# A change to a kernel

A Trainium2 kernel in Tile. Each change is traced through the code before it is run; then its result is given, and at the end why.

## The inputs

From the reference program:

~~~python
D_MODEL = 1024
BATCH = 1
SEQ = 512
DEPTH = 1
CHUNK = 64
D_BRANCH = D_MODEL // 2
D_CONV = D_BRANCH
CONV_WIDTH = 3
D_RWKV = D_BRANCH
RWKV_HEAD_DIM = 64
RWKV_HEADS = D_RWKV // RWKV_HEAD_DIM
DECAY_LORA = 64
AICL_LORA = 64
GATE_LORA = 128
MEM_LEN = 256
MEM_HEADS = 4
D_MEM = D_BRANCH
MEM_HEAD_DIM = D_MEM // MEM_HEADS
N_BRANCH = 3
D_IN_PROJ = 3 * D_CONV + 3 * D_RWKV + D_MEM
N_GROUPS = 8
EXPERTS_PER_GROUP = 8
N_EXPERTS = N_GROUPS * EXPERTS_PER_GROUP
TOP_K = 2
D_EXPERT = 512
ROUTE_BLOCK = 128
NORM_EPS = 1e-6
GN_EPS = 64e-5
kernel_name = "hybrid_conv_rwkv7_memxattn_hmoe_block"
~~~

The reference program's inputs, by name, type and shape:

~~~text
x: float32 [1, 512, 1024]
mem: float32 [1, 256, 1024]
g_mix: float32 [1, 1024]
g_mem: float32 [1, 1024]
w_in: float32 [1, 1024, 3584]
conv_w: float32 [1, 512, 3]
mu_rkv: float32 [1, 3, 512]
mu_wag: float32 [1, 3, 1024]
w_lora1: float32 [1, 1024, 64]
w_lora2: float32 [1, 64, 512]
w0: float32 [1, 512]
a_lora1: float32 [1, 1024, 64]
a_lora2: float32 [1, 64, 512]
a0: float32 [1, 512]
g_lora1: float32 [1, 1024, 128]
g_lora2: float32 [1, 128, 512]
k_k: float32 [1, 512]
k_a: float32 [1, 512]
r_k: float32 [1, 8, 64]
ln_x_w: float32 [1, 512]
ln_x_b: float32 [1, 512]
w_kv_mem: float32 [1, 1024, 1024]
w_branch: float32 [1, 3, 512, 1024]
w_gate: float32 [1, 1024, 3072]
b_gate: float32 [1, 3072]
w_o: float32 [1, 1024, 1024]
g_ffn: float32 [1, 1024]
w_router_group: float32 [1, 1024, 8]
b_router_group: float32 [1, 8]
w_router_expert: float32 [1, 1024, 64]
b_router_expert: float32 [1, 64]
w_exp_gate: float32 [1, 64, 1024, 512]
w_exp_up: float32 [1, 64, 1024, 512]
w_exp_down: float32 [1, 64, 512, 1024]
g_final: float32 [1024]
~~~

## The kernel

This version passes the check below. Parts that the changes do not touch are left out, as marked.

~~~python
from contextlib import ExitStack
from itertools import chain
import concourse.bass as bass
import concourse.tile as tile
from concourse import mybir
from concourse._compat import with_exitstack
F32 = mybir.dt.float32
F32R = mybir.dt.float32r
I32 = mybir.dt.int32
AF = mybir.ActivationFunctionType
OP = mybir.AluOpType
AX = mybir.AxisListType
BF = mybir.dt.bfloat16
PSUM = bass.MemoryType.PSUM
T, D, MEM = 512, 1024, 256
NT, ND = T // 128, D // 128
HD, C, NC = 64, 64, 8
DEC = 0.6065306597126334
EPS, GN_EPS = 1e-6, 64e-5
def _spans(widths):
    out, o = {}, 0
    for n, w in widths:
        out[n] = (o, o + w)
        o += w
    return out, o
_COLS = [("g_mix", 8), ("g_mem", 8), ("mu_wag", 24), ("conv_w", 12), ("mu_rkv", 12), ("w0", 4),
         ("a0", 4), ("k_k", 4), ("k_a", 4), ("r_k", 4), ("b_gate", 24), ("g_ffn", 8)]
# ... lines 28 to 34 stand in the diff
EV, OD = slice(0, 64), slice(64, 128)
@with_exitstack
def block_kernel(ctx, tc, I, out, dbg=None):
    nc = tc.nc
    const = ctx.enter_context(tc.tile_pool(name="const", bufs=1))
    pv = const.tile([128, NPV], F32, name="pv")
    nc.scalar.dma_start(pv, I["pv"])
    ident = const.tile([128, 128], F32, name="ident")
    nc.scalar.dma_start(ident, I["ident"])
    one = const.tile([128, 1], F32, name="one")
    nc.vector.memset(one, 1.0)
    def par(name, i=0, n=None):
        a, b = PV[name]
        return pv[:, a + i:(b if n is None else a + i + n)]
# ... lines 49 to 51 left out
    psum = ctx.enter_context(tc.tile_pool(name="psum", bufs=1, space=PSUM))
    pro = ctx.enter_context(ExitStack())
    keep = pro.enter_context(tc.tile_pool(name="keep", bufs=1))
    wpool = {"f": pro.enter_context(tc.tile_pool(name="wf", bufs=2))}
    def split(hi, lo, src):
        nc.scalar.activation(hi, src, AF.Copy)
        nc.vector.tensor_tensor(lo, src, f(hi), op=OP.subtract)
    def split_w(src, shape, tag="f"):
        wh = wpool[tag].tile([128] + shape, F32R, name="wh")
        wl = wpool[tag].tile([128] + shape, F32R, name="wl")
        nc.scalar.activation(wh, src, AF.Copy)
        cnt[0] += 1
        eng = nc.gpsimd if cnt[0] % 3 else nc.vector
        eng.tensor_tensor(wl, src, f(wh), op=OP.subtract)
        return wh, wl
    def mm3(ps, wh, wl, xh, xl, nk, first=True, last=True, skip=False):
        for k in range(nk):
# ... lines 69 to 83 stand in the diff
    keep2 = pro.enter_context(ExitStack())
    yk = keep2.enter_context(tc.tile_pool(name="yk", bufs=1))
    yr = [yk.tile([128, T], F32, name=f"yr{k}") for k in range(4)]
    hpool = pro.enter_context(ExitStack())
    wpool["r"] = hpool.enter_context(tc.tile_pool(name="wr", bufs=2))
    big = hpool.enter_context(tc.tile_pool(name="big", bufs=1))
    hh = big.tile([128, ND, T], F32R, name="hh")
    hl = big.tile([128, ND, T], F32R, name="hl")
    H1 = lambda k: hh[:, k]
    H2 = lambda k: hl[:, k]
    def norm_t(pool, src, n, g, th, tl):
        xs = pool.tile([128, n, D], F32, name="xs")
        ss = pool.tile([128, n], F32, name="ss")
        for t in range(n):
            nc.sync.dma_start(xs[:, t], src[t * 128:(t + 1) * 128])
        for t in range(n):
            junk = pool.tile([128, D], F32, name="junk")
            s = ss[:, t:t + 1]
            nc.scalar.activation(junk, xs[:, t], AF.Square, accum_out=s)
            nc.vector.tensor_scalar(s, s, 1.0 / D, EPS, op0=OP.mult, op1=OP.add)
            nc.vector.reciprocal(s, s)
            nc.scalar.activation(s, s, AF.Sqrt)
            nc.vector.tensor_scalar(xs[:, t], xs[:, t], s, None, op0=OP.mult)
        for k in range(ND):
            ps = psum.tile([128, n, 128], F32, name="pr", bufs=2)
            for t in range(n):
                nc.tensor.transpose(ps[:, t], xs[:, t, k * 128:(k + 1) * 128], ident)
            pf = ps.rearrange("p a b -> p (a b)")
            nc.scalar.activation(th[:, k], pf, AF.Copy, scale=par(g, k, 1))
            nc.vector.scalar_tensor_tensor(tl[:, k], pf, par(g, k, 1), f(th[:, k]), op0=OP.mult, op1=OP.subtract)
    with tc.tile_pool(name="xin", bufs=1) as xin:
        norm_t(xin, I["x"], NT, "g_mix", hh, hl)
    rw = hpool.enter_context(tc.tile_pool(name="rw", bufs=1))
    cst = rw.tile([128, NCC], F32, name="cst")
    nc.scalar.dma_start(cst, I["cst"])
    bones, mask_e, mask_o, strict, id2 = (cst[:, CC[n][0]:CC[n][1]] for n, _ in _CC)
    fil = hpool.enter_context(tc.tile_pool(name="fil", bufs=1))
    ym = [yk.tile([128, T], F32, name=f"ym{k}") for k in range(4)]
    with tc.tile_pool(name="att", bufs=1) as at:
        km = at.tile([128, 2, 4, MEM], F32R, name="km")
        vm = at.tile([128, 2, 2, 512], F32R, name="vm")
        with tc.tile_pool(name="mem", bufs=1) as mp:
            mh = mp.tile([128, ND, MEM], F32R, name="mh")
            ml = mp.tile([128, ND, MEM], F32R, name="ml")
            norm_t(mp, I["mem"], 2, "g_mem", mh, ml)
            for h in range(4):
                ps = acc_r("pr", MEM)
                dense(ps, I["w_k"][h], lambda k: mh[:, k], lambda k: ml[:, k], tag="r")
# ... lines 132 to 138 stand in the diff
                    ms = slice(m * 128, (m + 1) * 128)
                    nc.tensor.matmul(pvs[m], mh[:, k, ms], wh, start=k == 0, stop=False)
                    nc.tensor.matmul(pvs[m], mh[:, k, ms], wl, start=False, stop=False)
                    nc.tensor.matmul(pvs[m], ml[:, k, ms], wh, start=False, stop=k == ND - 1)
            for m in range(2):
                split(vm[:, 0, m], vm[:, 1, m], pvs[m])
        sc = 128.0 ** -0.5
        ah = at
        for h in range(4):
            q = ah.tile([128, 2, T], F32R, name="q", bufs=2)
            ps = acc_r("pr")
            dense(ps, I["w_in"][24 + h], H1, H2, tag="r")
# ... lines 151 to 153 left out
            for t2 in range(2):
                ps = psum.tile([128, 2, MEM], F32, name="pt", bufs=2)
                for i in range(2):
                    ts = slice((2 * t2 + i) * 128, (2 * t2 + i + 1) * 128)
# ... lines 158 to 160 left out
                nc.vector.tensor_reduce(s[:, 0], ps, axis=AX.X, op=OP.max)
                nc.vector.tensor_scalar(s[:, 0], s[:, 0], -sc, None, op0=OP.mult)
                for i in range(2):
                    nc.scalar.activation(P[:, 2 * t2 + i], ps[:, i], AF.Exp, scale=sc, bias=s[:, 0, i:i + 1],
# ... lines 165 to 169 left out
            for m in range(2):
                ps = acc_r("pr")
                for t in range(NT):
                    nc.tensor.transpose(ps[:, t * 128:(t + 1) * 128], P[:, t, m * 128:(m + 1) * 128], ident)
                split(PT[:, 0, m], PT[:, 1, m], ps)
            ps = acc_r("pr")
            hs = slice(h * 128, (h + 1) * 128)
            mm3(ps, lambda k: vm[:, 0, k, hs], lambda k: vm[:, 1, k, hs], lambda k: PT[:, 0, k], lambda k: PT[:, 1, k], 2)
            nc.scalar.activation(ym[h], ps, AF.Copy)
    tw = rw.tile([128, T], F32, name="tw")
    sgt = rw.tile([128, T], F32, name="sgt")
    w2 = rw.tile([128, 2, 512], F32, name="w2")
    nc.sync.dma_start(w2[0:64, 0], I["w_lora2"])
    nc.sync.dma_start(w2[64:128, 0], I["a_lora2"])
    nc.sync.dma_start(w2[:, 1], I["g_lora2"])
    with tc.tile_pool(name="lora", bufs=1) as lo:
        w1 = lo.tile([128, 8, 256], F32, name="w1")
        for nm, c0, n in (("w_lora1", 0, 64), ("a_lora1", 64, 64), ("g_lora1", 128, 128)):
            nc.sync.dma_start(w1[:, :, c0:c0 + n], I[nm].rearrange("(k p) c -> p k c", p=128))
        wq = lo.tile([128, 8, 256], F32, name="wq")
        mu = par("mu_wag").rearrange("p (i k) -> p i k", i=3)
        for i, (c0, n) in enumerate(((0, 64), (64, 64), (128, 128))):
            nc.vector.tensor_tensor(wq[:, :, c0:c0 + n], w1[:, :, c0:c0 + n],
                                    mu[:, i].unsqueeze(2).to_broadcast([128, 8, n]), op=OP.mult)
        nc.vector.tensor_tensor(w1, w1, wq, op=OP.subtract)
        for i in range(2):
            cs = slice(i * 128, (i + 1) * 128)
            ps = acc_r()
            dense_t(ps, wq[:, :, cs], H1, H2, tag="r")
            qs = lo.tile([128, 1 + T], F32, name="qs", bufs=2)
            nc.vector.memset(qs[:, 0:1], 0.0)
            nc.scalar.activation(qs[:, 1:], ps, AF.Copy)
            ps = acc_r()
            dense_t(ps, w1[:, :, cs], H1, H2, tag="r")
            if i == 0:
                nc.vector.tensor_tensor(tw, ps, qs[:, 0:T], op=OP.add)
                nc.scalar.activation(tw[0:64], tw[0:64], AF.Tanh)
            else:
                nc.vector.tensor_tensor(sgt, ps, qs[:, 0:T], op=OP.add)
                nc.scalar.activation(sgt, sgt, AF.Sigmoid)
    omu = rw.tile([128, 12], F32, name="omu")
    nc.vector.tensor_scalar(omu, par("mu_rkv"), -1.0, 1.0, op0=OP.mult, op1=OP.add)
    lnw = rw.tile([128, 4, HD], F32, name="lnw")
    lnb = rw.tile([128, 4, HD], F32, name="lnb")
    for nm, t in (("ln_x_w", lnw), ("ln_x_b", lnb)):
        v = I[nm].rearrange("o (q e j c) -> o q e j c", q=2, e=2, j=2)
        for e, rows in ((1, EV), (0, OD)):
            nc.scalar.dma_start(t[rows].rearrange("p (q j) c -> p q j c", q=2),
                                v[:, :, e].to_broadcast([64, 2, 2, HD]))
    def rwkv_pass(rp, ps_):
# ... lines 220 to 222 left out
        V = rp.tile([128, 2, 64 + T + 64], F32, name="V")
# ... lines 224 to 226 left out
        for j in range(2):
            p = 2 * ps_ + j
            def two(nm):
                t = rp.tile([128, 2, T], F32, name=nm, tag="b4", bufs=4)
                return t[:, 0], t[:, 1]
            r, kx = two("rk")
            for i, dst in ((1, kx), (0, r), (2, V[:, j, 64:64 + T])):
                ps = acc_r()
                dense(ps, I["w_in"][12 + 4 * i + p], H1, H2, tag="r")
                sh = rp.tile([128, 1 + T], F32, name="sh")
                nc.vector.memset(sh[:, 0:1], 0.0)
                nc.scalar.activation(sh[:, 1:], ps, AF.Copy, scale=par("mu_rkv", 4 * i + p, 1))
                nc.vector.scalar_tensor_tensor(dst, ps, omu[:, 4 * i + p:4 * i + p + 1], sh[:, 0:T],
                                               op0=OP.mult, op1=OP.add)
            sg, ai = two("sa")
# ... lines 242 to 251 left out
            for c in range(NC):
                cs = slice(c * C, c * C + C)
# ... lines 254 to 271 left out
            pb = psum.tile([128, NC], F32, name="pr", bufs=2)
# ... lines 273 to 288 left out
            for e, rows in ((0, EV), (1, OD)):
# ... lines 290 to 292 left out
                for c2 in range(NC // 2):
                    pt = psum.tile([128, 2, 256], F32, name="pt", bufs=2)
# ... lines 295 to 305 left out
        NB = 2 * NC
# ... lines 307 to 309 left out
        for b in range(4):
            rows = slice(32 * b, 32 * b + 32)
            o = (b % 2) * 32
            src = Uf[rows, :, o:o + 32].rearrange("s c t -> s t c")
# ... lines 314 to 329 left out
        for b in range(4):
            rows = slice(32 * b, 32 * b + 32)
# ... lines 332 to 338 left out
            pw = psum.tile([128, NB, 32], F32, name="pr", bufs=2)
# ... lines 340 to 342 left out
            pw = psum.tile([128, NB, 32], F32, name="pr", bufs=2)
# ... lines 344 to 350 left out
            pw = psum.tile([128, 2, 128], F32, name="pr", bufs=2)
# ... lines 352 to 363 left out
        for c in range(NC):
# ... lines 365 to 369 left out
            for e, rows, krows in HE:
                kr = slice(0, 128) if c else krows
                for j in range(2):
                    nc.tensor.matmul(pch[rows, 0, j], AR[kr, j, c, 3 * e], R[kr, j, e, 0], start=True, stop=True)
            nc.vector.tensor_copy(RH, pch[:, 0])
            for e, rows, _ in HE:
                for j in range(2):
                    nc.tensor.matmul(pch[rows, 1, j], Xt[rows, j * NC + c], RH[rows, j], start=True, stop=True)
            nc.vector.tensor_copy(R[EV, :, 0, 1], pch[EV, 1])
            nc.scalar.activation(R[OD, :, 1, 1], pch[OD, 1], AF.Copy)
            if c + 1 < NC:
                window(c + 1)
            for e, rows, _ in HE:
                for j in range(2):
                    o = pco[:, j] if e else pch[:, 2, j]
                    nc.tensor.matmul(o, E2[:, j, e, c], R[:, j, e, 1], start=True, stop=c == 0)
                    if c:
                        nc.tensor.matmul(o, AR[rows, j, c, 1:3].rearrange("p s t -> p (s t)"), R[rows, j, e, 0],
                                         start=False, stop=True)
            if c < NC - 1:
                nc.vector.tensor_copy(RV[c + 1][EV, :, 0, 0], pch[EV, 2])
                nc.scalar.activation(RV[c + 1][OD, :, 1, 0], pco[OD], AF.Copy)
            nc.vector.tensor_copy(Y[OD, c], pch[OD, 2])
            nc.scalar.activation(Y[EV, c], pco[EV], AF.Copy)
        st = rp.tile([128, 2, NC, 2], F32, name="st")
        Yq = rp.tile([128, NC, 2, HD], F32, name="Yq", tag="b4", bufs=4)
        bc = lambda a: a.unsqueeze(3).to_broadcast([128, NC, 2, HD])
        nc.vector.tensor_reduce(st[:, 0], Y, axis=AX.X, op=OP.add)
        nc.vector.tensor_scalar(st[:, 1], st[:, 0], 1.0 / HD, None, op0=OP.mult)
        nc.vector.tensor_tensor(Y, Y, bc(st[:, 1]), op=OP.subtract)
        nc.scalar.activation(Yq, Y, AF.Square)
        nc.vector.tensor_reduce(st[:, 0], Yq, axis=AX.X, op=OP.add)
        nc.vector.tensor_scalar(st[:, 1], st[:, 0], 1.0 / HD, GN_EPS, op0=OP.mult, op1=OP.add)
        nc.vector.reciprocal(st[:, 1], st[:, 1])
        nc.scalar.activation(st[:, 1], st[:, 1], AF.Sqrt)
        lw = lnw[:, 2 * ps_:2 * ps_ + 2].unsqueeze(1).to_broadcast([128, NC, 2, HD])
        lb = lnb[:, 2 * ps_:2 * ps_ + 2].unsqueeze(1).to_broadcast([128, NC, 2, HD])
        nc.gpsimd.tensor_tensor(bv, bv, lb, op=OP.add)
        nc.vector.tensor_tensor(Y, Y, bc(st[:, 1]), op=OP.mult)
        nc.vector.tensor_tensor(Y, Y, lw, op=OP.mult)
        nc.vector.tensor_tensor(Y, Y, bv, op=OP.add)
# ... lines 411 to 413 left out
        for i in range(2):
            m = 2 * ps_ + i
            ps = acc_r()
            ms = slice(i * 128, i * 128 + 128)
            mm3(ps, lambda k: g2h[:, ms], lambda k: g2l[:, ms], lambda k: sgh[:, 0], lambda k: sgh[:, 1], 1)
            nc.scalar.activation(yr[m], ps, AF.Copy)
        for half in range(2):
            ps = psum.tile([128, 4, 2, C], F32, name="pr", bufs=2)
            for c in range(4):
                nc.tensor.transpose(ps[:, c].rearrange("p e t -> p (e t)"),
                                    Y[:, half * 4 + c].rearrange("p j i -> p (j i)"), ident)
# ... lines 425 to 427 left out
    with tc.tile_pool(name="rp", bufs=1) as rp:
        rwkv_pass(rp, 0)
        rwkv_pass(rp, 1)
    def gate(n, m, dst):
        ps = acc_r("pf")
        dense(ps, I["w_gate"][8 * n + m], H1, H2)
        nc.scalar.activation(dst, ps, AF.Sigmoid, bias=par("b_gate", 8 * n + m, 1))
    def proj(n, m, yh, yl, g, first, eng=nc.gpsimd):
        ps = acc_r("pf")
        dense(ps, I["w_branch"][8 * n + m], lambda k: yh[k], lambda k: yl[k], 4)
        if first:
            nc.vector.tensor_tensor(z[m], ps, g, op=OP.mult)
        else:
            nc.vector.tensor_tensor(g, ps, g, op=OP.mult)
            eng.tensor_tensor(z[m], z[m], g, op=OP.add)
    def kept(nm, o, n=4, dt=F32R):
        return [keep.tile([128, T], dt, name=f"{nm}{k}", tag=f"y{o + k}") for k in range(n)]
    ych, ycl = kept("ych", 0), kept("ycl", 4)
    for ct in range(4):
        ps = acc_r("pf")
        dense(ps, I["w_in"][4 + ct], H1, H2)
        cu = fil.tile([128, T + 2], F32, name="cu")
        nc.vector.memset(cu[:, 0:2], 0.0)
        nc.scalar.activation(cu[:, 2:], ps, AF.Copy)
        ps = acc_r("pf")
        dense(ps, I["w_in"][8 + ct], H1, H2)
        nc.vector.tensor_tensor(cu[:, 2:], ps, cu[:, 2:], op=OP.mult)
        cv = fil.tile([128, T], F32, name="cv")
        nc.vector.tensor_scalar(cv, cu[:, 0:T], par("conv_w", ct, 1), None, op0=OP.mult)
        for i in (1, 2):
            nc.vector.scalar_tensor_tensor(cv, cu[:, i:i + T], par("conv_w", 4 * i + ct, 1), cv,
                                           op0=OP.mult, op1=OP.add)
        ps = acc_r("pf")
        dense(ps, I["w_in"][ct], H1, H2)
        nc.vector.tensor_tensor(cv, ps, cv, op=OP.mult)
        split(ych[ct], ycl[ct], cv)
    for m in range(ND):
        g = fil.tile([128, T], F32, name="g", bufs=2)
        gate(0, m, g)
        proj(0, m, ych, ycl, g, True)
    ymh, yml = kept("ymh", 0), kept("yml", 4)
    for k in range(4):
        split(ymh[k], yml[k], ym[k])
    for m in range(ND):
        g = fil.tile([128, T], F32, name="g", bufs=2)
        gate(2, m, g)
        proj(2, m, ymh, yml, g, False)
    G1 = kept("G1", 0, ND, F32)
    for m in range(ND):
# ... lines 477 to 502 stand in the diff
    def slot(shape):
        i = nload[0] % sum(RING)
        nload[0] += 1
        return ring[0 if i < RING[0] else 1 if i < RING[0] + RING[1] else 2].tile(shape, F32, name=f"w{i}")
    def wload(src, parts=1):
        w = slot([128, 4096])
        n = 4096 // parts
        ready.append(w)
        for i in range(parts):
            nc.sync.dma_start(w[:, i * n:i * n + n], src[:, i * n:i * n + n])
            yield
    def w_in_p(w, e):
        return w[e].rearrange("(p k) c -> p (k c)", p=128)
    def group_loads(g, parts=1):
        for n in ("w_exp_gate", "w_exp_up", "w_exp_down"):
            ld = [wload(w_in_p(I[n], 2 * g + a), parts) for a in range(2)]
            yield from zip(*ld) if g == NG - 1 else chain(*ld)
    def ahead(n):
# ... lines 521 to 533 stand in the diff
            yrl.append(yk.tile([128, T], F32R, name=f"yrl{k}", tag=f"yr{k - 1}"))
        yrh.append(yk.tile([128, T], F32R, name=f"yrh{k}", tag=f"ym{k}"))
        split(yrh[k], yrl[k], yr[k])
    for m in range(ND):
        proj(1, m, yrh, yrl, G1[m], False, nc.vector)
        if m:
            zl.append(keep.tile([128, T], F32R, name=f"zl{m}", tag=f"z{m - 1}"))
        zh += kept("zh", m, 1)
# ... lines 542 to 559 stand in the diff
        nc.scalar.activation(sq, ps, AF.Square)
        if m == 1:
            sr = tp.tile([128, 1], F32, name="sr", bufs=1)
            nc.scalar.activation(sr, sq[:, 0:1], AF.Sqrt)
        for t in range(NT):
            nc.tensor.matmul(lg[:, t, 0:72], x2t[:, t * 128:(t + 1) * 128], wr[:, m], start=m == 0 and t == 0,
                             stop=False, skip_group_check=True)
        if 0 < m < ND - 1:
            nc.gpsimd.tensor_tensor(sqs, sqs, sq, op=OP.add)
        if m >= ND - 2:
            s = sqs if m == ND - 2 else sq
            for t in range(NT):
                nc.tensor.matmul(lg[:, t, 72:73], s[:, t * 128:(t + 1) * 128], one, start=False,
                                 stop=m == ND - 1 and t == NT - 1, skip_group_check=True)
        pt = acc_r("pr")
# ... lines 575 to 595 stand in the diff
    nc.scalar.activation(rs, rs, AF.Sqrt)
    L = lp.tile([128, NT, 72], F32, name="L")
    for t in range(NT):
        V.scalar_tensor_tensor(L[:, t], lg[:, t, 0:72], rs[:, t:t + 1], rb, op0=OP.mult, op1=OP.add)
    def small(nm, *shape, dt=F32):
        return lp.tile([128] + list(shape), dt, name=nm)
    def last(a, n):
        return a.unsqueeze(len(a.shape)).to_broadcast(list(a.shape) + [n])
    dsc = desc.unsqueeze(1).to_broadcast([128, NT, 8])
    def argmax(nm, x):
        m = small(nm + "x", NT)
        V.tensor_reduce(m, x, axis=AX.X, op=OP.max)
        h = small(nm + "h", NT, 8)
        V.tensor_tensor(h, x, last(m, 8), op=OP.is_equal)
        V.tensor_tensor(h, h, dsc, op=OP.mult)
        i = small(nm + "i", NT)
        V.tensor_reduce(i, h, axis=AX.X, op=OP.max)
        V.tensor_tensor(h, h, last(i, 8), op=OP.is_equal)
# ... lines 614 to 616 left out
    pick = mo.tile([128, NT, 8, 8], F32, name="pick", tag="ht", bufs=2)
    V.tensor_tensor(pick, L[:, :, 8:72].rearrange("p t (g e) -> p t g e", e=8), last(og, 8), op=OP.mult)
    el = small("el", NT, 8)
    V.tensor_reduce(el, pick.rearrange("p t g e -> p t e g"), axis=AX.X, op=OP.add)
    m1, o1 = argmax("e1", el)
    el2 = small("el2", NT, 8)
    V.scalar_tensor_tensor(el2, o1, -3.0e38, el, op0=OP.mult, op1=OP.add)
    m2, o2 = argmax("e2", el2)
    O = small("O", 2, NT, 64, dt=BF)
    for i, o in enumerate((o1, o2)):
        V.tensor_tensor(O[:, i].rearrange("p t (g e) -> p t g e", e=8), last(og, 8),
                        o.unsqueeze(2).to_broadcast([128, NT, 8, 8]), op=OP.mult)
    A = small("A", NT, 64, dt=BF)
    V.tensor_tensor(A, O[:, 0], O[:, 1], op=OP.add)
    trib = small("trib", 128, dt=BF)
    nc.gpsimd.tensor_copy(trib, tri)
    oneb = small("oneb", 128, dt=BF)
    nc.gpsimd.memset(oneb, 1.0)
    pos = psum.tile([128, NT + 1, 64], F32, name="pos", tag="pco")
    for t in (NT, 0, 1, 2, 3):
        for u in range(min(t + 1, NT)):
            nc.tensor.matmul(pos[:, t], trib if u == t else oneb, A[:, u], start=u == 0, stop=u == min(t, NT - 1))
    comb = small("comb", 2, NT)
    eg = small("eg", NT, 8)
    V.tensor_tensor(eg, lg8, last(mg, 8), op=OP.subtract)
    nc.scalar.activation(eg, eg, AF.Exp)
    p2 = small("p2", NT)
    V.tensor_tensor(p2, m2, m1, op=OP.subtract)
    nc.scalar.activation(p2, p2, AF.Exp)
    sg_ = small("sgs", NT)
    V.tensor_reduce(sg_, eg, axis=AX.X, op=OP.add)
# ... lines 648 to 653 stand in the diff
    nc.gpsimd.memset(m64, -float(CAP))
    ge = small("ge", 64)
    V.tensor_scalar(ci, pos[:, NT], float(127 - CAP), None, op0=OP.add)
    V.tensor_scalar(nb[:, 1:], ci, -128, None, op0=OP.bitwise_and)
    V.tensor_tensor_scan(ge, m64.to_broadcast([128, 64]), nb[:, 0:64], float(NG * 128), OP.add, OP.add)
    pe = small("pe", NT, 64)
    V.tensor_tensor(pe, pos[:, 0:NT], e64.unsqueeze(1).to_broadcast([128, NT, 64]), op=OP.add)
    sv = small("sv", NT, 64)
# ... lines 662 to 732 stand in the diff
        nc.scalar.activation(o, acc[:, t], AF.Square, accum_out=s)
        nc.vector.tensor_scalar(s, s, 1.0 / D, EPS, op0=OP.mult, op1=OP.add)
        nc.vector.reciprocal(s, s)
        nc.scalar.activation(s, s, AF.Sqrt)
        if t < 1:
            nc.scalar.activation(o, acc[:, t], AF.Copy, scale=s)
            nc.gpsimd.tensor_tensor(o, o, gfin, op=OP.mult)
        for n in range(2):
            cs = slice(n * 512, n * 512 + 512)
# ... lines 742 to 749 stand in the diff
                for a, r in enumerate(rows):
                    nc.tensor.matmul(ps[r], xgt[:, k, r], w[a][:, k * 512:(k + 1) * 512],
                                     start=k == 0, stop=k == 7, skip_group_check=True)
# ... lines 753 to 767 stand in the diff
                for n in range(2):
                    nc.tensor.matmul(py[n][r], ht[:, k, r], wd[a][:, k * 1024 + n * 512:k * 1024 + n * 512 + 512],
                                     start=k == 0, stop=k == 3, skip_group_check=True)
        ys = []
        for n in range(2):
            yh = mo.tile([128, 512], F32R, name="yh", bufs=2)
            yl = mo.tile([128, 512], F32R, name="yl", bufs=2)
            nc.scalar.activation(yh, py[n], AF.Copy, scale=wcol)
            nc.vector.scalar_tensor_tensor(yl, py[n], wcol, f(yh), op0=OP.mult, op1=OP.subtract)
            ys.append((yh, yl))
        for t in range(NT):
            for n, (yh, yl) in enumerate(ys):
                pm = acc_r("pf")
                nc.tensor.matmul(pm, oh[:, t * 128:(t + 1) * 128], yh, start=True, stop=False)
                nc.tensor.matmul(pm, oh[:, t * 128:(t + 1) * 128], yl, start=False, stop=True)
                a = acc[:, t, n * 512:(n + 1) * 512]
# ... lines 784 to 822 stand in the diff
            V.tensor_tensor_scan(bs, one.to_broadcast([128, 65]), nb, 0.0, OP.mult, OP.add)
            V.tensor_scalar(bs, bs, 1.0 / 128, None, op0=OP.mult)
            for h in range(0, NO, 8):
                be = mo.tile([128, 8, 64], F32, name="be", tag="yl", bufs=2)
                V.tensor_tensor(be, bs[:, 1:65].unsqueeze(1).to_broadcast([128, 8, 64]), last(b16[:, h:h + 8], 64), op=OP.is_le)
                V.tensor_reduce(nof[:, h:h + 8], be, axis=AX.X, op=OP.add)
            V.tensor_scalar(nof[:, 0:NO], nof[:, 0:NO], 63.0, None, op0=OP.min)
            V.tensor_copy(nof[:, NO:NO + 1], bs[:, 64:65])
            V.tensor_copy(nov, nof)
def _tiles(w):
    import numpy as np
    k, n = w.shape[0] // 128, w.shape[1] // 128
    return np.ascontiguousarray(w.reshape(k, 128, n, 128).transpose(2, 1, 0, 3))
def _pack(inp):
    import numpy as np
    def nat(v):
        return v.reshape(-1, 128).T
    def pair(v):
        return v.reshape(-1, 2, 2, 2, 64).transpose(0, 1, 3, 2, 4).reshape(-1, 128).T
    cols = {
        "g_mix": nat(inp["g_mix"]), "g_mem": nat(inp["g_mem"]), "mu_wag": nat(inp["mu_wag"]),
        "conv_w": nat(inp["conv_w"].reshape(512, 3).T), "mu_rkv": pair(inp["mu_rkv"].reshape(3, 512)),
        "b_gate": nat(inp["b_gate"]), "g_ffn": nat(inp["g_ffn"]),
    }
    for n in ("w0", "a0", "k_k", "k_a", "r_k"):
        cols[n] = pair(inp[n].reshape(1, 512))
    return np.ascontiguousarray(np.concatenate([cols[n] for n, _ in _COLS], axis=1))
def _consts():
    import numpy as np
    p = np.arange(128)
    t = np.arange(64)
    s = (p % 64)[:, None]
# ... lines 855 to 866 stand in the diff
        "mask_o": np.concatenate([incl, one], 1),
        "strict": (s < t).astype(np.float32),
        "id2": (s == t).astype(np.float32),
    }
    return [np.ascontiguousarray(np.concatenate([c[n] for n, _ in cols], axis=1)) for cols in (_CC, _RC)]
_WHOLE = ("x", "mem", "w_lora1", "w_lora2", "a_lora1", "a_lora2", "g_lora1", "g_lora2", "ln_x_w", "ln_x_b", "g_ffn",
          "w_exp_gate", "w_exp_up", "w_exp_down")
def host_arrays(inputs):
    import numpy as np
    a = {n: np.asarray(v) for n, v in inputs.items()}
# ... lines 877 to 884 stand in the diff
    r["w_gate"] = _tiles(a["w_gate"][0])
    r["w_branch"] = np.concatenate([_tiles(b) for b in a["w_branch"][0]], axis=0)
    r["w_o"] = _tiles(a["w_o"][0])
    r["w_k"] = _tiles(a["w_kv_mem"][0][:, :512])
    r["w_v"] = np.ascontiguousarray(a["w_kv_mem"][0][:, 512:])
    for n in _WHOLE:
        r[n] = np.ascontiguousarray(a[n] if n in ("ln_x_w", "ln_x_b", "g_ffn") else a[n][0])
    r["w_r"] = np.ascontiguousarray(
        np.concatenate([a["w_router_group"][0], a["w_router_expert"][0]], axis=1).reshape(8, 128, 72).transpose(1, 0, 2))
    r["b_r"] = np.concatenate([a["b_router_group"], a["b_router_expert"]], axis=1)
    r["g_final"] = a["g_final"]
    return r
def kernel(**inputs):
    import concourse.bacc as bacc
    from concourse.bass_utils import run_bass_kernel_spmd
    nc = bacc.Bacc("TRN2", target_bir_lowering=False, num_devices=1)
    arrays, aps = {}, {}
    for n, a in host_arrays(inputs).items():
        arrays[f"in_{n}_dram"] = a
        aps[n] = nc.dram_tensor(f"in_{n}_dram", a.shape, mybir.dt.from_np(a.dtype), kind="ExternalInput").ap()
    out = nc.dram_tensor("out_0_dram", (1, T, D), F32, kind="ExternalOutput").ap()
# ... lines 906 to 909 left out
~~~

## The check

Each version is built for the chip and then run in the instruction-level simulator with its race detector on. The run must end, and the outputs must be finite and agree with the reference within bounds. A version can fail by a data race, a semaphore race, a deadlock, NaN or inf, wrong values, a read of memory that it has not written, or a refusal by the build. The simulator fills memory that was never written with NaN and refuses most reads of bytes that still belong to an earlier tile. Tile gives a tile its slot at its first write; tiles of one tag take their slots in the order in which the code first writes them, while other ready work may be reordered; a deadlock over slots is found when the kernel is built.

## Change 1, to the kernel above

~~~diff
--- before.py
+++ after.py
@@ -28,7 +28,7 @@
 PV, NPV = _spans(_COLS)
 _CC = [("bones", 128), ("mask_e", 128), ("mask_o", 128), ("strict", 64), ("id2", 64)]
 CC, NCC = _spans(_CC)
-_RC = [("iota", 128), ("tri", 128), ("e64", 64), ("desc", 8), ("tokid", 8)]
+_RC = [("iota", 128), ("tri", 128), ("e64", 64), ("desc", 8), ("b16", 16)]
 RC, NRC = _spans(_RC)
 NG, NO = 32, 16
 CAP = 64
@@ -69,15 +69,16 @@
             for i, (w, x) in enumerate(((wh, xh), (wh, xl), (wl, xh))):
                 nc.tensor.matmul(ps, w(k), x(k), start=first and k == 0 and i == 0,
                                  stop=last and k == nk - 1 and i == 2, skip_group_check=skip)
-    def dense_t(ps, t, xh, xl, nk=8, tag="f", first=True):
+    def dense_t(ps, t, xh, xl, nk=8, tag="f", first=True, last=True, skip=False):
         for k0 in range(0, nk, 4):
             wh, wl = split_w(t[:, k0:k0 + 4], [4, 128], tag)
             mm3(ps, lambda k: wh[:, k], lambda k: wl[:, k], lambda k: xh(k0 + k), lambda k: xl(k0 + k), 4,
-                first=first and k0 == 0, last=k0 + 4 == nk, skip=not first)
+                first=first and k0 == 0, last=last and k0 + 4 == nk, skip=skip)
     def dense(ps, src, xh, xl, nk=8, tag="f", first=True):
-        t = wpool[tag].tile([128, nk, 128], F32, name="wsrc")
-        nc.sync.dma_start(t, src)
-        dense_t(ps, t, xh, xl, nk, tag, first)
+        for k0 in range(0, nk, 4):
+            t = wpool[tag].tile([128, 4, 128], F32, name="wsrc", bufs=4)
+            nc.sync.dma_start(t, src[:, k0:k0 + 4])
+            dense_t(ps, t, lambda k: xh(k0 + k), lambda k: xl(k0 + k), 4, tag, first and k0 == 0, k0 + 4 == nk, not first)
     def acc_r(nm="pr", n=T):
         return psum.tile([128, n], F32, name=nm, bufs=2)
     z = [keep.tile([128, T], F32, name=f"z{m}") for m in range(ND)]
@@ -132,7 +133,7 @@
                 split(km[:, 0, h], km[:, 1, h], ps)
             pvs = [acc_r("pr"), acc_r("pr")]
             for k in range(ND):
-                wv = wpool["r"].tile([128, 512], F32, name="wv", tag="wsrc")
+                wv = wpool["r"].tile([128, 512], F32, name="wv", tag="wsrc", bufs=4)
                 nc.sync.dma_start(wv, I["w_v"][k * 128:(k + 1) * 128])
                 wh, wl = split_w(wv, [512], "r")
                 for m in range(2):
@@ -477,26 +478,20 @@
         gate(1, m, G1[m])
     hpool.close()
     late = ctx.enter_context(tc.tile_pool(name="late", bufs=1, side="right"))
-    acc = late.tile([128, NT, D], F32, name="acc")
-    sid = late.tile([128, 64], F32, name="sid")
-    b16 = sid[:, 48:64]
     nb = late.tile([128, 65], I32, name="nb")
-    nc.scalar.dma_start(sid, I["sid"])
     gft = late.tile([128, 8], F32, name="gft")
     nc.scalar.dma_start(gft, I["g_ffn"].rearrange("o (p k) -> p (o k)", p=128))
     rc = late.tile([128, NRC], F32, name="rc")
     nc.scalar.dma_start(rc, I["rc"])
-    iota, tri, e64, desc, tokid = (rc[:, RC[n][0]:RC[n][1]] for n, _ in _RC)
-    tokid = tokid.rearrange("p (t i) -> p t i", i=2)
+    iota, tri, e64, desc, b16 = (rc[:, RC[n][0]:RC[n][1]] for n, _ in _RC)
     rb = late.tile([128, 72], F32, name="rb")
     nc.scalar.dma_start(rb, I["b_r"].to_broadcast([128, 72]))
-    NB = NG + NO
-    idx = late.tile([128, NB], I32, name="idx")
-    wsl = late.tile([128, 2, NB], F32, name="wsl")
+    identb = late.tile([128, 128], BF, name="identb")
+    nc.vector.tensor_copy(identb, ident)
     nov = late.tile([128, NO + 1], I32, name="nov")
-    dram = ctx.enter_context(tc.tile_pool(name="dram", bufs=1, space=bass.MemoryType.DRAM))
-    x2d = dram.tile([T, D], F32, name="x2d")
-    RING = (7, 1, 1)
+    sl = late.tile([128, 2, NT], F32, name="sl")
+    vals = late.tile([128, 2, NT, 6], BF, name="vals")
+    RING = (6, 1, 1)
     ring = [ctx.enter_context(tc.tile_pool(name="ringa", bufs=1, side="right"))]
     nload = [0]
     ready = []
@@ -521,13 +516,8 @@
         for _ in range(n):
             next(first)
     first = chain(group_loads(0, 4), group_loads(1, 4))
-    tq = ExitStack()
-    tpa = tq.enter_context(tc.tile_pool(name="tpa", bufs=2, side="right"))
-    wr = tpa.tile([128, ND, 72], F32, name="wr", bufs=1)
-    nc.scalar.dma_start(wr, I["w_r"])
-    nc.vector.tensor_tensor(wr, wr, par("g_ffn").unsqueeze(2).to_broadcast([128, ND, 72]), op=OP.mult)
-    yrl = [tpa.tile([128, T], F32R, name="yrl0", bufs=1)]
-    zl = [tpa.tile([128, T], F32R, name="zl0", bufs=1)]
+    yrl = [late.tile([128, T], F32R, name="yrl0", tag="acc")]
+    zl = [late.tile([128, T], F32R, name="zl0", tag="l2")]
     yrh, zh = [], []
     for k in range(4):
         if k:
@@ -542,18 +532,24 @@
         split(zh[m], zl[m], z[m])
         ahead(1)
     keep2.close()
+    acc = late.tile([128, NT, D], F32, name="acc", tag="acc")
+    xb = ctx.enter_context(tc.tile_pool(name="xb", bufs=1, side="right"))
+    xb = [xb.tile([128, NT, ND, 128], BF, name=f"xb{i}") for i in range(3)]
     tp = pro.enter_context(tc.tile_pool(name="tp", bufs=2))
+    wr = tp.tile([128, ND, 72], F32, name="wr", bufs=1)
+    nc.scalar.dma_start(wr, I["w_r"])
+    nc.vector.tensor_tensor(wr, wr, par("g_ffn").unsqueeze(2).to_broadcast([128, ND, 72]), op=OP.mult)
     sqs = tp.tile([128, T], F32, name="sqs", bufs=1)
     lg = psum.tile([128, NT, 80], F32, name="lg", tag="pc")
     for m in range(ND):
-        xs = tpa.tile([128, NT, 128], F32, name="xs")
-        nc.scalar.dma_start(xs, I["x"].rearrange("(t p) d -> p t d", p=128)[:, :, m * 128:m * 128 + 128])
+        xs = wpool["f"].tile([128, NT, 128], F32, name="xs", tag="wsrc", bufs=4)
+        nc.sync.dma_start(xs, I["x"].rearrange("(t p) d -> p t d", p=128)[:, :, m * 128:m * 128 + 128])
         ps = acc_r("pf")
         for t in range(NT):
             nc.tensor.matmul(ps[:, t * 128:(t + 1) * 128], xs[:, t], ident, is_transpose=True,
                              start=t == 0, stop=False, skip_group_check=True)
         dense(ps, I["w_o"][m], lambda k: zh[k], lambda k: zl[k], first=False)
-        ahead(3 if m < 4 else 2)
+        ahead(2)
         x2t = tp.tile([128, T], F32, name="x2t")
         nc.scalar.activation(x2t, ps, AF.Copy)
         sq = sqs if m == 0 else tp.tile([128, T], F32, name="sq")
@@ -575,21 +571,20 @@
         for t in range(NT):
             nc.tensor.transpose(pt[:, t * 128:(t + 1) * 128], x2t[:, t * 128:(t + 1) * 128], ident)
         nc.vector.tensor_copy(acc[:, :, m * 128:m * 128 + 128], pt.rearrange("p (t c) -> p t c", t=NT))
-        if m % 4 == 3:
-            cs = slice(m // 4 * 512, m // 4 * 512 + 512)
-            nc.scalar.dma_start(x2d.rearrange("(t p) d -> p t d", p=128)[:, :, cs], acc[:, :, cs])
+        ptv = pt.rearrange("p (t q k) -> p t k q", t=NT, k=ND)
+        xv = [x[:, :, :, 16 * m:16 * m + 16] for x in xb]
+        d = tp.tile([128, NT, ND, 16], F32, name="d", bufs=1)
+        nc.scalar.activation(xv[0], ptv, AF.Copy)
+        nc.vector.tensor_tensor(d, ptv, xv[0], op=OP.subtract)
+        nc.scalar.activation(xv[1], d, AF.Copy)
+        nc.vector.tensor_tensor(xv[2], d, xv[1], op=OP.subtract)
     pro.close()
-    tq.close()
     mo = ctx.enter_context(tc.tile_pool(name="mo", bufs=1))
-    srow = mo.tile([128, 2, T], F32, name="srow")
     lat = ExitStack()
     lp = lat.enter_context(tc.tile_pool(name="lat", bufs=1))
     ring.append(ctx.enter_context(tc.tile_pool(name="ringb", bufs=1, side="right")))
     ahead(4)
     V = nc.vector
-    xg = [mo.tile([128, D], F32, name=f"xg{i}") for i in range(2)]
-    for i in range(2):
-        nc.gpsimd.memset(xg[i], 0.0)
     rs = lp.tile([128, NT], F32, name="rs")
     V.tensor_scalar(rs, lg[:, :, 72], 1.0 / D, EPS, op0=OP.mult, op1=OP.add)
     V.reciprocal(rs, rs)
@@ -648,6 +643,14 @@
     V.scalar_tensor_tensor(comb[:, 0], p2, 1.0, sg_, op0=OP.add, op1=OP.mult)
     V.reciprocal(comb[:, 0], comb[:, 0])
     V.tensor_tensor(comb[:, 1], comb[:, 0], p2, op=OP.mult)
+    d = small("d", 2, NT, 2)
+    V.tensor_copy(d[:, :, :, 0], comb)
+    V.tensor_copy(d[:, :, :, 1], rs.unsqueeze(1).to_broadcast([128, 2, NT]))
+    vv = vals.rearrange("p i t (c j) -> p i t c j", j=3)
+    for j in range(3):
+        V.tensor_copy(vv[:, :, :, :, j], d)
+        if j < 2:
+            V.tensor_tensor(d, d, vv[:, :, :, :, j], op=OP.subtract)
     ci = small("ci", 64, dt=I32)
     nc.gpsimd.memset(nb[:, 0:1], 0)
     m64 = small("m64", 1)
@@ -662,71 +665,41 @@
     V.scalar_tensor_tensor(sv, pos[:, 0:NT], float(CAP), ge.unsqueeze(1).to_broadcast([128, NT, 64]),
                            op0=OP.is_ge, op1=OP.mult)
     V.tensor_tensor(sv, sv, pe, op=OP.add)
-    sl = small("sl", 2, NT)
     Os = mo.tile([128, 2, NT, 64], F32, name="Os", tag="ht", bufs=2)
     V.tensor_tensor(Os, O, sv.unsqueeze(1).to_broadcast([128, 2, NT, 64]), op=OP.mult)
     V.tensor_reduce(sl, Os, axis=AX.X, op=OP.add)
-    si = small("si", 2, NT, dt=I32)
-    sp = small("sp", 2, NT, dt=I32)
-    sq_ = small("sq_", 2, NT, dt=I32)
-    V.tensor_copy(si, sl)
-    V.tensor_scalar(sp, si, 127, None, op0=OP.bitwise_and)
-    V.tensor_scalar(sq_, si, 7, None, op0=OP.logical_shift_right)
-    tabi = psum.tile([128, 2, NB], F32, name="tabi", tag="pt", bufs=2)
-    Qs, eqs = [], []
-    for i in range(2):
-        Q = mo.tile([128, NT, 128], BF, name="Q", tag="hid", bufs=2)
-        V.tensor_tensor(Q, iota.unsqueeze(1).to_broadcast([128, NT, 128]), last(sp[:, i], 128), op=OP.is_equal)
-        eq = lp.tile([128, NT, NB], BF, name="eq", bufs=2)
-        V.tensor_tensor(eq, iota[:, 0:NB].unsqueeze(1).to_broadcast([128, NT, NB]), last(sq_[:, i], NB), op=OP.is_equal)
-        Rb = lp.tile([128, NT, 2, NB], BF, name="Rb", bufs=2)
-        V.tensor_tensor(Rb, eq.unsqueeze(2).to_broadcast([128, NT, 2, NB]), last(tokid, NB), op=OP.mult)
-        for t in range(NT):
-            nc.tensor.matmul(tabi.rearrange("p a b -> p (a b)"), Q[:, t], Rb[:, t].rearrange("p a b -> p (a b)"),
-                             start=i == 0 and t == 0, stop=i == 1 and t == NT - 1)
-        Qs.append(Q)
-        eqs.append(eq)
-    ihi = small("ihi", NB)
-    V.tensor_scalar(ihi, tabi[:, 0], 1.0, None, op0=OP.subtract)
-    idx2 = small("idx2", 2, dt=I32)
-    V.tensor_tensor(idx2, tabi[:, 1, 0:2], ihi[:, 0:2], op=OP.add)
-    V.tensor_tensor(idx, tabi[:, 1], ihi, op=OP.add)
-    def gather(i, col):
-        nc.gpsimd.indirect_dma_start(out=xg[i], out_offset=None, in_=x2d[:, :],
-                                     in_offset=bass.IndirectOffsetOnAxis(ap=col, axis=0),
-                                     bounds_check=T - 1, oob_is_err=False)
-    for g in range(2):
-        gather(g, idx2[:, g:g + 1])
-    tab = psum.tile([128, 2, NB], F32, name="tab", tag="pt", bufs=2)
-    for i in range(2):
-        Qf = mo.tile([128, NT, 128], F32, name="Qf", tag="yh", bufs=2)
-        nc.scalar.activation(Qf, Qs[i], AF.Copy)
-        Rm = mo.tile([128, NT, 2, NB], F32, name="Rm", tag="xgt", bufs=2)
-        V.tensor_tensor(Rm[:, :, 0], eqs[i], last(comb[:, i], NB), op=OP.mult)
-        V.tensor_tensor(Rm[:, :, 1], eqs[i], last(rs, NB), op=OP.mult)
-        for t in range(NT):
-            nc.tensor.matmul(tab.rearrange("p a b -> p (a b)"), Qf[:, t], Rm[:, t].rearrange("p a b -> p (a b)"),
-                             start=i == 0 and t == 0, stop=i == 1 and t == NT - 1)
-    V.tensor_copy(wsl, tab)
-    for i in range(2):
-        ps = acc_r("pr")
-        for t in range(NT):
-            nc.tensor.transpose(ps[:, t * 128:(t + 1) * 128], sl[:, i, t:t + 1].to_broadcast([128, 128]), ident)
-        nc.scalar.activation(srow[:, i], ps, AF.Copy)
     lat.close()
     ring.append(ctx.enter_context(tc.tile_pool(name="ringc", bufs=1)))
-    def transposed(src, n, nm, bufs, scale=None):
-        dst = mo.tile([128, n, 128], F32, name=nm, bufs=bufs)
-        v = src.rearrange("s (p k) -> s k p", k=n)
-        for k4 in range(0, n, 4):
+    oe = late.tile([128, 2, NT, 128], BF, name="oe", tag="l2")
+    iotab = iota.unsqueeze(1).to_broadcast([128, NT, 128])
+    def select(at, base):
+        oT = mo.tile([128, NT, 128], BF, name="oT", bufs=2)
+        sg = mo.tile([128, 2, NT], F32, name="sg", bufs=2)
+        V.tensor_scalar(sg, at, base, None, op0=OP.subtract)
+        for i in range(2):
+            V.tensor_tensor(oe[:, i], iotab, last(sg[:, i], 128), op=OP.is_equal)
+        V.tensor_tensor(oT, oe[:, 0], oe[:, 1], op=OP.add)
+        xgt = mo.tile([128, ND, 128], F32, name="xgt", bufs=2)
+        for k4 in range(0, ND, 4):
             ps = psum.tile([128, 4, 128], F32, name="pt", bufs=2)
             for k in range(4):
-                nc.tensor.transpose(ps[:, k], v[:, k4 + k], ident)
-            if scale is None:
-                nc.scalar.activation(dst[:, k4:k4 + 4], ps, AF.Copy)
-            else:
-                nc.vector.tensor_tensor(dst[:, k4:k4 + 4], ps, last(scale[:, k4:k4 + 4], 128), op=OP.mult)
-        return dst
+                for t in range(NT):
+                    for j, x in enumerate(xb):
+                        nc.tensor.matmul(ps[:, k], x[:, t, k4 + k], oT[:, t], start=t == 0 and j == 0,
+                                         stop=t == NT - 1 and j == 2)
+            V.tensor_tensor(xgt[:, k4:k4 + 4], ps, last(gft[:, k4:k4 + 4], 128), op=OP.mult)
+        ps = psum.tile([128, 6], F32, name="pf", bufs=2)
+        for i in range(2):
+            for t in range(NT):
+                nc.tensor.matmul(ps, oe[:, i, t], vals[:, i, t], start=i == 0 and t == 0, stop=i == 1 and t == NT - 1)
+        wr = mo.tile([128, 2], F32, name="wr", bufs=2)
+        V.tensor_reduce(wr, ps.rearrange("p (c j) -> p c j", j=3), axis=AX.X, op=OP.add)
+        oh = mo.tile([128, T], F32R, name="oh", bufs=2)
+        ps = acc_r("pf")
+        for t in range(NT):
+            nc.tensor.matmul(ps[:, t * 128:(t + 1) * 128], oT[:, t], identb, start=True, stop=True)
+        nc.scalar.activation(oh, ps, AF.Copy)
+        return xgt, wr[:, 0:1], wr[:, 1:2], oh
     def norm(t, gfin):
         o = slot([128, D])
         s = mo.tile([128, 1], F32, name="s", bufs=4)
@@ -742,8 +715,8 @@
             if t >= 1:
                 nc.vector.scalar_tensor_tensor(o[:, cs], acc[:, t, cs], s, gfin[:, cs], op0=OP.mult, op1=OP.mult)
             nc.sync.dma_start(out[t * 128:(t + 1) * 128, cs], o[:, cs])
-    def mlp(i, wg, wu, wd, wcol, rcol, sidc, rows, gfin=None):
-        xgt = transposed(xg[i], 8, "xgt", 2, gft)
+    def mlp(sel, wg, wu, wd, rows, gfin=None):
+        xgt, wcol, rcol, oh = sel
         pg, pu = (psum.tile([128, 512], F32, name=nm) for nm in ("pc", "pco"))
         for ps, w in ((pg, wg), (pu, wu)):
             for k in range(8):
@@ -753,15 +726,15 @@
         hid = mo.tile([128, 512], F32, name="hid", bufs=2)
         nc.scalar.activation(hid, pg, AF.Silu, scale=rcol)
         nc.vector.scalar_tensor_tensor(hid, pu, rcol, hid, op0=OP.mult, op1=OP.mult)
-        ht = transposed(hid, 4, "ht", 2)
+        ht = mo.tile([128, 4, 128], F32, name="ht", bufs=2)
+        ps = psum.tile([128, 4, 128], F32, name="pt", bufs=2)
+        for k in range(4):
+            nc.tensor.transpose(ps[:, k], hid.rearrange("s (p k) -> s k p", k=4)[:, k], ident)
+        nc.scalar.activation(ht, ps, AF.Copy)
         if gfin is not None:
             sr = mo.tile([128, 1], F32, name="sr")
             nc.scalar.activation(sr, hid[:, 0:1], AF.Square)
             nc.scalar.activation(sr, sr, AF.Sqrt)
-        oh = mo.tile([128, T], F32R, name="oh", bufs=2)
-        ot = mo.tile([128, T], F32, name="ot", tag="yl", bufs=2)
-        nc.vector.tensor_scalar(ot, srow[:, 0], sidc, None, op0=OP.is_equal)
-        nc.vector.scalar_tensor_tensor(oh, srow[:, 1], sidc, ot, op0=OP.is_equal, op1=OP.add)
         py = [psum.tile([128, 512], F32, name="pr", bufs=2) for n in range(2)]
         for k in range(4):
             for a, r in enumerate(rows):
@@ -784,39 +757,32 @@
                 nc.vector.tensor_tensor(a, a, pm, op=OP.add)
             if gfin is not None:
                 norm(t, gfin)
-    def overflow(i):
+    def overflow():
         n_over = nc.values_load(nov[0:1, NO:NO + 1], min_val=0, max_val=NO)
-        cur = mo.tile([128, 1], F32, name="cur")
-        nc.vector.tensor_copy(cur, sid[:, NG:NG + 1])
+        at = mo.tile([128, 2, NT], F32, name="at")
+        V.tensor_scalar(at, sl, 128.0 * NG, None, op0=OP.subtract)
         with tc.For_i(0, n_over, 1):
             e = nc.values_load(nov[0:1, 0:1], engines=[mybir.EngineType.SP], min_val=0, max_val=63)
-            gather(i, idx[:, NG:NG + 1])
             for n in ("w_exp_gate", "w_exp_up", "w_exp_down"):
                 for _ in wload(I[n][bass.ds(e, 1)].rearrange("o (p k) c -> p (o k c)", p=128)):
                     pass
-            mlp(i, *[[w] for w in ready[6:]], wsl[:, 0, NG:NG + 1], wsl[:, 1, NG:NG + 1], cur, (slice(0, 128),))
+            mlp(select(at, 0.0), *[[w] for w in ready[6:]], (slice(0, 128),))
             del ready[6:]
-            nc.vector.tensor_scalar(cur, cur, 128.0, None, op0=OP.add)
-            for tab_, lo, hi in ((idx, NG, NB), (wsl, NG, NB), (nov, 0, NO)):
-                tab_ = tab_ if len(tab_.shape) == 3 else tab_.unsqueeze(1)
-                sh = mo.tile([128, tab_.shape[1], NO], tab_.dtype, name=f"sh{lo}{tab_.shape[1]}")
-                nc.vector.tensor_copy(sh[:, :, 0:NO - 1], tab_[:, :, lo + 1:hi])
-                nc.vector.tensor_copy(tab_[:, :, lo:hi - 1], sh[:, :, 0:NO - 1])
+            V.tensor_scalar(at, at, 128.0, None, op0=OP.subtract)
+            sh = mo.tile([128, NO], I32, name="sh")
+            V.tensor_copy(sh[:, 0:NO - 1], nov[:, 1:NO])
+            V.tensor_copy(nov[:, 0:NO - 1], sh[:, 0:NO - 1])
     HALF = (slice(0, 64), slice(64, 128))
     for g in range(NG):
-        i = g % 2
-        if g > 1:
-            gather(i, idx[:, g:g + 1])
         for _ in first if g == 1 else group_loads(g, 4 if g == NG - 1 else 1) if g else ():
             pass
         if g == NG - 1:
             gfin = slot([128, D])
             nc.sync.dma_start(gfin, I["g_final"].unsqueeze(0).to_broadcast([128, D]))
         if g == NG // 2:
-            overflow(1 - i)
+            overflow()
         w, ready[:6] = ready[:6], []
-        mlp(i, w[0:2], w[2:4], w[4:6], wsl[:, 0, g:g + 1], wsl[:, 1, g:g + 1], sid[:, g:g + 1], HALF,
-            gfin if g == NG - 1 else None)
+        mlp(select(sl, 128.0 * g), w[0:2], w[2:4], w[4:6], HALF, gfin if g == NG - 1 else None)
         if g == 0:
             bs = mo.tile([128, 65], F32, name="bs", tag="oh", bufs=2)
             nof = mo.tile([128, NO + 1], F32, name="nof")
@@ -855,12 +821,10 @@
     incl = (s <= t).astype(np.float32)
     one = np.ones((128, 64), np.float32)
     rows = {
-        "iota": p, "e64": 64 * t, "desc": 8 - np.arange(8),
+        "iota": p, "e64": 64 * t, "b16": np.arange(16), "desc": 8 - np.arange(8),
     }
     c = {n: np.broadcast_to(v.astype(np.float32), (128, len(v))) for n, v in rows.items()}
     c["tri"] = (p[:, None] < p[None]).astype(np.float32)
-    c["tokid"] = np.stack([np.broadcast_to(128 * np.arange(4), (128, 4)), np.broadcast_to(p[:, None] + 1, (128, 4))],
-                          axis=2).reshape(128, 8).astype(np.float32)
     c |= {
         "bones": ((p // 64)[:, None] == (p // 64)[None]).astype(np.float32),
         "mask_e": np.concatenate([one, incl], 1),
@@ -877,8 +841,6 @@
     r = {"pv": _pack(a)}
     r["cst"], r["rc"] = _consts()
     r["ident"] = np.eye(128, dtype=np.float32)
-    r["sid"] = np.concatenate([128 * np.arange(48)[None] + np.arange(128)[:, None],
-                               np.broadcast_to(np.arange(16), (128, 16))], axis=1).astype(np.float32)
     w = a["w_in"][0]
     rkv = w[:, 1536:3072].reshape(1024, 3, 2, 2, 2, 64).transpose(0, 1, 2, 4, 3, 5).reshape(1024, 1536)
     r["w_in"] = _tiles(np.concatenate([w[:, :1536], rkv, w[:, 3072:]], axis=1))
~~~

### Trace

1. Hunks in order.
- `_RC` loses tokid and gains b16 (16 columns).
- `dense` loads in halves: wsrc [128,4,128], bufs=4. `dense_t` gains `last` and `skip`. wv also takes bufs=4.
- late pool: acc moves to tag "acc" shared with yrl0, zl0 takes tag "l2" (later oe), and identb, sl, vals are new. `RING` goes from (7,1,1) to (6,1,1).
- tpa is removed. xb is a new right-side pool of three BF tiles, wr moves to tp, and xs moves to wsrc and the sync queue. `ahead(3 if m < 4 else 2)` becomes `ahead(2)`.
- x2d stores are removed. xb is filled from pt through d.
- srow, xg, the index tables and the gathers are removed. `vals` holds a three-way BF split of comb and rs.
- `select` builds oT by compares and an add, and xgt, wr and oh by matmul. `mlp` takes `sel`, and `overflow` shifts `at` by 128.
- Host: b16 is added to rows, sid is removed.

2. `dense` closures. For w_in, nk=8: trip k0=0 passes first=True, last=False. Trip k0=4 passes first=False, last=True. Inside `dense_t`, nk=4, so its own k0 is 0, and the outer lambda adds dense's k0 at call time, within the same trip. H1(4..7) is therefore read on the second trip. `start` is True on exactly one matmul. With `first=False` (w_o), `skip` is True for both halves, as it was. The bare `dense_t` calls use nk=8 with last=True and close the group at k0=4.

3. Does wsrc grow? It was 2 × 4096 bytes and is now 4 × 2048. wv and xs are both 2048 bytes. No change in size.

4. Shared tags in late. yrl0 is read by `proj(1, m, ...)`. acc is first written in the m loop, after those reads are traced, so its write waits for a release that can come. zl0 is read by `dense(ps, I["w_o"][m], ...)` for m=0..7. oe is first written in `select`, later again. Neither wait points forward.

5. Space in the m loop, in bytes. late: acc 16384, l2 2048, nb 288, gft 32, rc 344×4=1376, rb 288, identb 256, nov 96, sl 32, vals 96, together 20896. ringa 6×16384=98304, xb 24576: right side 143776. Left: const 480+512+32=1024, keep 16384+16384, wf 16384, tp 2304+2048+4096+4096+32+2048=14624, together 64800. The sum is 208576 against about 212,800. Lines 49 to 51 are left out, so a further const tile cannot be excluded there.

6. Space in the expert loop. Right side is 143776+16384 (ringb)=160160. Left: const 1024, ringc 16384, mo: oT 2048, sg 64, xgt 8192, wr 64, oh 4096, s 128, hid 4096, ht 4096, yh 4096, yl 4096, sr 32, at 32, sh 64, nof 96, together 31200. The total is 208768, which leaves about 4,000 bytes.

7. Does prefetch reach a ring pool that is not open yet? Before ringb exists, `ahead(1)` runs 8 times and `ahead(2)` 8 times, so 24 steps. Group 0 is six wloads of 4 parts, 24 steps, which fill slots 0..5 in ringa. `ahead(4)` after `ring.append` takes load 6 into ringb. The 25th step is after the append, so indexing is sound. Load 7 goes to ringc at g=1, after its append.

8. New operands. xb, oT, identb, oe and vals are all BF, so each matmul pairs BF with BF into F32 PSUM. For PSUM, the Trainium skill allows VectorE at most one tensor input, and `V.tensor_tensor(xgt..., ps, last(gft...))` has one. No GpSimd instruction added touches PSUM. The xb list comprehension still sees the pool under the name xb, since the rebinding happens after it ends.

9. xb values. hi, then d = x−hi, then mid, then the remainder give three BF pieces. Column 16m+a of the p axis with q·8+k inside block m matches row p·8+k of the "(p k)" weight layout. oT has at most one match per token and slot, since the two chosen experts have distinct slots. All of this is consistent.

10. The ring with 8 slots, ordinary trips. g=0 consumes loads 0..5. g=1 has 6..11, slots 6,7,0,1,2,3, and slots 0..3 were read by mlp of g=0, traced earlier. A middle trip, g=8, has loads 48..53 in slots 0..5, whose former tiles, loads 40..45, belong to g=6 and g=7. These are traced earlier, so they are released.

11. The ring at g=16. The code runs `group_loads(g, ...)` first, then `if g == NG // 2: overflow()`, then `w, ready[:6] = ready[:6], []` and mlp. Loads made by then: groups 0 to 16, 17×6=102, and `gfin` is only at g=31. Group 16 is loads 96..101; 96 mod 8 = 0, so slots 0..5. `overflow` then calls wload for `("w_exp_gate", "w_exp_up", "w_exp_down")`: loads 102, 103, 104 take 102 mod 8 = 6, 7, and 104 mod 8 = 0.

12. Who holds slot 0? Load 96, group 16's first w_exp_gate, is `ready[0]`. Its readers are the gate matmuls of mlp for g=16, written after the whole `tc.For_i(0, n_over, 1)` block. ringa has bufs=1 and the tag is w0, so the write `nc.sync.dma_start(w[...], ...)` for the overflow's w_exp_down needs load 96's tile released. That release depends on matmuls behind the loop.

13. Could those matmuls move ahead of the loop and break the cycle? They are written after the loop. The same mlp also takes pc and pco after the overflow's tiles of those tags, and those are first written inside the loop. So the release sits behind the loop, and the loop body sits behind the release.

14. Was that present before? With sum(RING)=9, group 16 sat in 96..101 mod 9 = 6,7,8,0,1,2 and the overflow took 3,4,5. Those held loads 93..95 of group 15, already read. A group of 6 plus 3 overflow tiles, numbered in a row, needs 9 slots; 8 cannot hold them at any alignment.

15. The last trip, for completeness: group 31 is loads 189..194 (slots 5,6,7,0,1,2), gfin is 195 in slot 3, and the norm tiles 196..199 take slots 4,5,6,7, all with earlier readers. Nothing further there.

16. Weighing. The slot cycle does not depend on data: the loop body is built whatever n_over is, so the build should meet it while giving the overflow's third load its slot. The space totals fit by about 4 KiB, and no illegal operand was found that would refuse the kernel sooner. The forecast is a deadlock over ring slot w0, found at build.

Verdict before the run: it deadlocks (chance of passing: 4 in 100).

### Result

The version deadlocked.

~~~text
DeadlockException: Deadlock detected!
Tile w0_9643 (needed by I-9617, BassTileLoopBlock from kernel.py::764) is waiting for a slot of tag 'w0' (without tag= or offset=, a tile's tag is its name) of pool 'ringa' (bufs=1); all of that tag's slots are held by w0_9589.
Tile w1_10079 (needed by I-10080, InstDMACopy from kernel.py::507) is waiting for a slot of tag 'w1' (without tag= or offset=, a tile's tag is its name) of pool 'ringa' (bufs=1); all of that tag's slots are held by w1_9591.
Tile w2_10081 (needed by I-10082, InstDMACopy from kernel.py::507) is waiting for a slot of tag 'w2' (without tag= or offset=, a tile's tag is its name) of pool 'ringa' (bufs=1); all of that tag's slots are held by w2_9593.
Tile w3_10083 (needed by I-10084, InstDMACopy from kernel.py::507) is waiting for a slot of tag 'w3' (without tag= or offset=, a tile's tag is its name) of pool 'ringa' (bufs=1); all of that tag's slots are held by w3_9595.
Tile w4_10085 (needed by I-10086, InstDMACopy from kernel.py::507) is waiting for a slot of tag 'w4' (without tag= or offset=, a tile's tag is its name) of pool 'ringa' (bufs=1); all of that tag's slots are held by w4_9597.
Tile w5_10087 (needed by I-10088, InstDMACopy from kernel.py::507) is waiting for a slot of tag 'w5' (without tag= or offset=, a tile's tag is its name) of pool 'ringa' (bufs=1); all of that tag's slots are held by w5_9599.
If the tiles on a line above must be live at the same time, raise bufs= for their tag or give some of them another tag.
  line 868, in kernel: with tile.TileContext(nc) as tc:
~~~

## Trying a fix

Steps 11 to 14 found this fault. Tile w0_9643, wanted by loop block I-9617, is load 104 in slot 0; its holder w0_9589 is load 96, read only after the loop. The lines for w1_10079 to w5_10087 are loads 105 to 109, group 17, queued behind the same block.

~~~diff
--- before.py
+++ after.py
@@ -767,6 +767,6 @@
                 for _ in wload(I[n][bass.ds(e, 1)].rearrange("o (p k) c -> p (o k c)", p=128)):
                     pass
-            mlp(select(at, 0.0), *[[w] for w in ready[6:]], (slice(0, 128),))
-            del ready[6:]
+            mlp(select(at, 0.0), *[[w] for w in ready], (slice(0, 128),))
+            del ready[:]
             V.tensor_scalar(at, at, 128.0, None, op0=OP.subtract)
             sh = mo.tile([128, NO], I32, name="sh")
@@ -775,4 +775,6 @@
     HALF = (slice(0, 64), slice(64, 128))
     for g in range(NG):
+        if g == NG // 2:
+            overflow()
         for _ in first if g == 1 else group_loads(g, 4 if g == NG - 1 else 1) if g else ():
             pass
@@ -780,6 +782,4 @@
             gfin = slot([128, D])
             nc.sync.dma_start(gfin, I["g_final"].unsqueeze(0).to_broadcast([128, D]))
-        if g == NG // 2:
-            overflow()
         w, ready[:6] = ready[:6], []
         mlp(select(sl, 128.0 * g), w[0:2], w[2:4], w[4:6], HALF, gfin if g == NG - 1 else None)
~~~

At the start of trip 16 `ready` is empty, so the overflow's loads become 96 to 98 in slots 0 to 2, last used by loads 88 to 90 of groups 14 and 15, all read earlier. Group 16 then takes 99 to 104, slots 3 to 7 and 0, after the loop. No tile is added, so the space total stays, and numbering from group 17 on is unchanged. What remains is a fault in the new matmul selection or its values that the deadlock hid. Chance of passing: 86 in 100.

The patched version passed the check.

The pass confirms that the ring deadlock is gone and that nothing hidden behind it fails the check; the patched version was not run on a chip. The patch cures the fault. All six group 16 loads are now written behind the loop, although five of them and the overflow's three would fit eight slots. No further place needs mending.

## Why change 1 failed

A tile loaded before a loop block and read after it, by readers that cannot go first, keeps its slot through the whole block, so no tile that the body loads may need that slot. The slot rule is the one in the check's text and in the message; the arithmetic comes from the code.

Before the change `RING = (7, 1, 1)` gave nine slots, exactly six for the waiting group and three for the overflow. The overflow then took slots whose earlier loads had already been read.

On a chip. The build stops while the instructions are being ordered, so no program exists and nothing reaches a chip.

The trace in hindsight. The forecast was right. Steps 11 and 12 decided it, step 13 explains why the readers cannot go first, and the nine-slot count of step 14 recounts correctly. The loads 189 to 194 of step 15, gfin in slot 3 and the norm tiles in 4 to 7 also recount, with the three overflow loads counted once. The build failure left the values of steps 2 and 9 untested for this version. The patched version keeps those lines, and its pass supports them and the finding of steps 5 and 6 that the space suffices. Step 5 rested partly on left-out const lines and said so.

To carry over. When a ring of single-buffered slots shrinks, find the tiles loaded before each loop block and read after it by readers that cannot go first: no tile that the body loads may fall on one of their slots. Two tiles of the body may share a slot where the last use of the first does not wait for the second. Take the load number modulo the new ring size at that point.
